# A change to a kernel

A Trainium2 kernel in raw Bass. Each change is traced through the code before it is run; then its result is given, and at the end why.

## The inputs

From the reference program:

~~~python
D_MODEL = 1024
BATCH = 1
SEQ = 512
DEPTH = 2
GRID_W = 64
CTX_LEN = 256
N_EVEN = (DEPTH + 1) // 2
N_ODD = DEPTH // 2
EPS = 1e-6
ROPE_THETA = 10000.0
CONV_K = 5
Q_BLOCK = 128
DN_HEADS = 8
DN_DK = 128
DN_DV = 128
DN_CHUNK = 64
SSD_HEADS = 16
SSD_HEAD_DIM = 64
SSD_GROUPS = 2
SSD_STATE = 128
SSD_CHUNK = 128
SSD_INNER = SSD_HEADS * SSD_HEAD_DIM
DA_HEADS = 8
DA_DIM = 64
MLA_HEADS = 8
MLA_Q_RANK = 512
MLA_KV_RANK = 256
MLA_NOPE = 128
MLA_ROPE = 64
MLA_V = 128
FFN_HIDDEN = ((8 * D_MODEL + 3 * 256 - 1) // (3 * 256)) * 256
DN_QK = DN_HEADS * DN_DK
DN_VW = DN_HEADS * DN_DV
SSD_BC = SSD_GROUPS * SSD_STATE
EV_CONV = 2 * DN_QK + DN_VW + SSD_INNER + 2 * SSD_BC
EV_GATE = DN_VW + SSD_INNER
EV_SMALL = 4 * DN_HEADS + 2 * SSD_HEADS
EV_IN = EV_CONV + EV_GATE + EV_SMALL
EV_CONV_SPLITS = [DN_QK, 2 * DN_QK, 2 * DN_QK + DN_VW, 2 * DN_QK + DN_VW + SSD_INNER, 2 * DN_QK + DN_VW + SSD_INNER + SSD_BC]
EV_MIX = DN_VW + SSD_INNER
DA_QK = DA_HEADS * 2 * DA_DIM
~~~

The reference program's inputs, by name, type and shape:

~~~text
x: float32 [1, 512, 1024]
c: float32 [1, 1024]
ctx: float32 [1, 256, 1024]
c_ctx: float32 [1024]
ada_w: float32 [2, 1024, 6144]
ada_b: float32 [2, 6144]
norm_mix: float32 [2, 1024]
norm_ffn: float32 [2, 1024]
ffn_w_in: float32 [2, 1024, 5632]
ffn_w_out: float32 [2, 2816, 1024]
ev_w_in: float32 [1, 1024, 6720]
ev_conv_w: float32 [1, 5, 4608]
ev_conv_b: float32 [1, 4608]
dn_a_log: float32 [1, 2, 8]
dn_dt_bias: float32 [1, 2, 8]
dn_norm: float32 [1, 128]
ssd_a_log: float32 [1, 2, 16]
ssd_dt_bias: float32 [1, 2, 16]
ssd_d: float32 [1, 16]
ssd_norm: float32 [1, 1024]
ev_w_out: float32 [1, 2048, 1024]
od_w_in: float32 [1, 1024, 3904]
da_q_norm: float32 [1, 64]
da_k_norm: float32 [1, 64]
da_lambda: float32 [1, 4, 64]
da_sub_norm: float32 [1, 128]
mla_q_a_norm: float32 [1, 512]
mla_w_uq: float32 [1, 512, 1536]
mla_kv_a_norm: float32 [1, 256]
mla_w_ukv: float32 [1, 256, 2048]
mla_q_norm: float32 [1, 192]
mla_k_norm: float32 [1, 192]
od_w_out: float32 [1, 2048, 1024]
~~~

## The kernel

This version passes the check below. Parts that the changes do not touch are left out, as marked.

~~~python
import math
from contextlib import ExitStack
import numpy as np
import concourse.bass as bass
from concourse import mybir
P = 128
D = 1024
KD = D // P
LAT = 512
CTX = 256
T = LAT + CTX
HALF = T // 2
# ... lines 13 to 68 left out
ADA_FIRST = 8
# ... lines 70 to 76 stand in the diff
    out = np.zeros((P, C_ALL), np.float32)
# ... lines 78 to 97 left out
def schedule():
    table, slab, use, chunk = {}, 0, 0, 0
    stages = [("in0", 26, 1), ("out0", 8, 0)]
# ... lines 101 to 107 stand in the diff
        slab += n
# ... lines 109 to 115 stand in the diff
SITEMS = ((0, 4), (0, 5), (1, 4), (1, 5), (0, 0), (0, 3), (0, 1), (0, 2), (1, 0), (1, 3), (1, 1), (1, 2))
SUNITS = {0: (0, 0), 1: (0, 1), 2: (1, 0), 3: (1, 1), 4: (0, 2), 6: (0, 3), 7: (0, 4), 8: (0, 5), 9: (1, 2), 10: (1, 3), 11: (1, 4),
          12: (1, 5)}
SFIN = {2: ((0, 4),), 3: ((0, 5),), 4: ((1, 4),), 5: ((1, 5),), 8: ((0, 1),), 9: ((0, 2),), 10: ((0, 0),), 11: ((0, 3),),
# ... lines 120 to 123 left out
SQUARED0 = {r: sum(len(SQUARED[x]) for x in range(1, r)) for r in (1, 2, 3)}
ADDED = {r: [(k, parts) for k, parts in SQUARED[r] if 0 < k < KD - 1] for r in (1, 2, 3)}
# ... lines 126 to 132 stand in the diff
          "ss_su": ("rec_su", 20), "ss_ssum": ("dn_ss", 2), "sd_turn": ("dn_x6", 12), "sd_bc": ("dn_y5", 12), "sd_tok": ("dn_kv", 24),
# ... lines 134 to 144 left out
def small_vectors(a):
    v = np.zeros((P, SMALL), np.float32)
    def put(col, src):
        src = np.asarray(src).reshape(-1, P)
# ... lines 149 to 163 left out
    for col, src in ((V_DAQ, a["da_q_norm"]), (V_DAK, a["da_k_norm"]),
                     (V_MQR, a["mla_q_norm"][:, P:P + 64]), (V_MKR, a["mla_k_norm"][:, P:P + 64])):
# ... lines 166 to 177 left out
def slabs(a):
    S = schedule()
# ... lines 180 to 190 left out
    cols("out0", by_row(a["ev_w_out"][0]), 8, P)
# ... lines 192 to 199 stand in the diff
    cols("qk1", w1, 8, 256)
# ... lines 201 to 210 left out
    gate = np.zeros((P, KD, P), np.float32)
    gate[:, :, 0:64] = w0[:, :, EV_MAIN:EV_IN]
    return out, gate.reshape(P, KD * P)
def ada_blocks(w):
# ... lines 215 to 219 left out
    rows = np.asarray(w).transpose(0, 2, 1).reshape(48, 2, P, D).transpose(0, 2, 1, 3)
# ... lines 221 to 223 left out
def build(nc, a, out, scr):
    f32, f32r = mybir.dt.float32, mybir.dt.float32r
    ALU, ACT, AX = mybir.AluOpType, mybir.ActivationFunctionType, mybir.AxisListType
    ds = bass.ds
    S = schedule()
    whole = ExitStack()
    table = {}
    def sig(name):
        name = SHARED[name][0] if name in SHARED else name
        if name not in table:
            table[name] = whole.enter_context(nc.semaphore(name))
        return table[name]
    def past(name):
        return SHARED[name][1] if name in SHARED else 0
    def tile(stack, name, shape, dt=f32):
        return stack.enter_context(nc.sbuf_tensor(name, [P] + shape, dt))
    with whole:
# ... lines 241 to 246 left out
        raw = [raws[:, j, :] for j in range(2)]
# ... lines 248 to 253 left out
        gone = tile(whole, "gone", [36 * 48])
# ... lines 255 to 258 left out
        ps = whole.enter_context(nc.psum_tensor("ps", [P, 8, 512], f32))
# ... lines 260 to 268 left out
        def banks(b, n, w):
            return ps[:, b:b + n, :].rearrange("p b n -> p (b n)")[:, 0:w]
        def halved(pair):
            return ps[:, 2 * pair:2 * pair + 2, 0:HALF]
        def in_halves(t):
            return t.rearrange("p (x n) -> p x n", x=2)
# ... lines 275 to 277 left out
        Wh = [tile(gemm, f"Wh{j}", [2048], f32r) for j in range(2)]
        Wl = [tile(gemm, f"Wl{j}", [2048], f32r) for j in range(2)]
        with ExitStack() as st:
            Hh, Hl = tile(st, "Hh", [KD, T], f32r), tile(st, "Hl", [KD, T], f32r)
# ... lines 282 to 298 left out
            with ExitStack() as s2:
# ... lines 300 to 306 stand in the diff
                uh, ul = ([tile(s2, f"{n}{j}", [T], f32r) for j in range(2)] for n in ("uh", "ul"))
                tile(s2, "unused", [1024])
# ... lines 309 to 365 left out
        def place(name, kb, shape, dt=f32):
            with ExitStack() as st:
                if kb:
                    tile(st, f"{name}_at", [256 * kb])
                return tile(st, name, shape, dt)
# ... lines 371 to 380 left out
        cbd = place("cbd", 14, [P + NT * 32])
        cbf, dte = cbd[:, 0:P], cbd[:, P:P + NT * 32].rearrange("p (t n) -> p t n", t=NT)
# ... lines 383 to 388 stand in the diff
        das, dak, mkh, mkl, mqh, mql, mrs = ([place(f"{n}{j}", at + (b0, b1)[j], shape, f32r) for j in range(2)] for n, at, b0, b1, shape in (
# ... lines 390 to 402 left out
        def loop(eng, n, body, first=0):
            if n - 1 > first:
                with eng.Fori(first, n - 1) as i:
                    body(i, False)
            body(n - 1, True)
# ... lines 408 to 414 left out
        def wide(t, k=KD, w=256):
            return t[:, 0:k * w].rearrange("p (k n) -> p k n", k=k)
        def load_slab(sp, n, i):
            w = width(n, i)
            sp.wait_ge(sig("slab_lo"), 2 * i + n + 1)
            for x in range(2):
                h = slice(x * w // 2, (x + 1) * w // 2)
                src = a["slabs"][n + 2 * i, :, h] if type(i) is int else \
                    a["slabs"][ds(2 * i + n, 1), :, h].rearrange("a p n -> p (a n)")
                sp.dma_start(raw[n % 2][:, h], src).then_inc(sig(f"slab_in{n % 2}"), 16)
        def width(n, i):
            n = n + 2 * i if type(i) is int else n
            if n == S["lat1"][0] + 3 or S["uq1"][0] <= n < S["ukv1"][0]:
# ... lines 428 to 434 stand in the diff
            if before is not None:
                act.wait_ge(sig("gemm_done"), before)
            nc.scalar.activation(Wh[n % 2][:, 0:w], raw[n % 2][:, 0:w], ACT.Copy).then_inc(sig("slab_hi"), 1)
        def lo_slab(pool, n, i):
            w = width(n, i)
            pool.wait_ge(sig("slab_hi"), 2 * i + n + 1)
            nc.gpsimd.tensor_tensor(Wl[n % 2][:, 0:w], raw[n % 2][:, 0:w], Wh[n % 2][:, 0:w].bitcast(f32),
                                    ALU.subtract).then_inc(sig("slab_lo"), 1)
# ... lines 443 to 461 left out
        def slab_ready(pe, n, i):
            pe.wait_ge(sig("slab_lo"), 2 * i + n + 3)
        def pe_wide(pe, name, k, hh, hl, w, ready=None, r=None):
# ... lines 465 to 479 left out
            def body(i, last, slabs=(0, 1)):
                for jj in slabs:
# ... lines 482 to 484 left out
                    for cc in range(2):
                        lw, ll = wide(Wh[slot], k), wide(Wl[slot], k)
                        ins = product(pe, cc, 2 * i + u0 + jj,
                                      lambda c: (lw[:, c, cc * P:(cc + 1) * P], ll[:, c, cc * P:(cc + 1) * P]),
                                      lambda c, t0, t1: (hh[:, c, t0:t1], hl[:, c, t0:t1]), k, w,
                                      ready=ready if jj == 0 and cc == 0 else None)
# ... lines 491 to 497 stand in the diff
            if r == 2:
                pe.wait_ge(sig("ada_taken"), ADA_ROWED + 32)
# ... lines 500 to 503 left out
        def pe_out(pe, name, r, tokens, w, order=None, arrived=None):
            n0, ns, u0, c0 = S[name]
            def chunk(k, j, **more):
                lw, ll = wide(Wh[(n0 + k) % 2], 16, P), wide(Wl[(n0 + k) % 2], 16, P)
                def ready(s):
# ... lines 509 to 532 left out
        def first_mixed(pe, k, s0, s1):
            n0, ns, u0, c0 = S["out0"]
# ... lines 535 to 542 left out
            product(pe, k, u0 if s0 == 0 else None, lambda c: (lw[:, c, :], ll[:, c, :]), mixed_tokens, 16, T,
# ... lines 544 to 562 stand in the diff
                chunk(k, k, use=u0 + k // 2)
# ... lines 564 to 571 left out
        def normed(pe, r):
            return lambda s: pe.wait_ge(sig(("lo_even", "lo_odd")[s % 2]), 4 * r + s // 2 + 1)
        def pe_rows(pe, name, k, hh, hl):
            n0, ns, u0, c0 = S[name]
            def body(i, last):
# ... lines 577 to 619 left out
            def step(c):
                normed(pe, 0)(c)
                if c == 0:
                    pe.wait_ge(sig("gate_lo"), 1)
                    slab_ready(pe, 0, 0)
                    for cc in range(2):
                        pe.wait_ge(sig(f"gemm_evac{cc}"), 1)
                for cc, (h, l) in enumerate(((wide(Wh[0]), wide(Wl[0])), (wide(gWh, KD, P), wide(gWl, KD, P)))):
                    wh, wl = h[:, c, 0:P], l[:, c, 0:P]
                    for b, _, t0, t1 in EVEN:
                        o = ps[:, 2 * cc + b, 0:HALF]
                        nc.tensor.matmul(o, wh, Hh[:, c, t0:t1], start=(c == 0), stop=False)
                        nc.tensor.matmul(o, wh, Hl[:, c, t0:t1], start=False, stop=False)
                        ins = nc.tensor.matmul(o, wl, Hh[:, c, t0:t1], start=False, stop=(c == KD - 1))
                    if c == KD - 1:
                        ins.then_inc(sig("gates_done" if cc else "gemm_done"), 1)
# ... lines 636 to 981 left out
        UNITS = []
        for first, n, w, span, gain, r in ((0, 8, LAT, 64, V_DAQ, 0), (8, 8, T, 64, V_DAK, 1), (36, 1, T, 64, V_MKR, 3),
                                           (16, 8, LAT, P, V_MQN, None), (24, 4, LAT, 64, V_MQR, 2), (28, 8, T, P, V_MKN, None)):
# ... lines 985 to 1073 left out
        ITEMS = []
        for hh in range(2):
# ... lines 1076 to 1083 left out
        def pe_attention(pe):
# ... lines 1085 to 1144 left out
            def turn(i, first, last):
                for n in range(12):
                    if not (last and n == 11):
                        scores(i, n + 1)
                    two, one = ((i, n - x) if n >= x else (i - 1, n - x + 12) for x in (2, 1))
# ... lines 1150 to 1164 left out
            turned(3, 11, 0)
# ... lines 1166 to 1180 stand in the diff
                if k >= 2:
# ... lines 1182 to 1204 left out
        def pairbank(pair, w):
            return banks(2 * pair, 2, w)
        def act_sums(act, r, w, wides, ready=None, weights=None):
# ... lines 1208 to 1258 left out
        def act_out(act, name, r):
# ... lines 1260 to 1272 left out
            for k in range(KD):
# ... lines 1274 to 1276 left out
                if k in (1, 4):
                    act.wait_ge(sig(f"gemm_evac{k // 4}"), u0 + 5)
                    act_square(act, r, 8 + k // 4)
            hi_slab(act, n0 + 9, 0, before=c0 + 8)
            act_root(act, r, 1)
# ... lines 1282 to 1288 stand in the diff
            for s in range(3):
                hi_slab(act, n0 + s + 1, 0, before=c0 + 2 * s)
# ... lines 1291 to 1305 left out
        def act_stage(act, name, evac, prefetch=True, begun=False):
            n0, ns, _, c0 = S[name]
            def body(i, last, taken=False):
                for jj in range(2):
                    if not (last and jj == 1 and not prefetch) and not (taken and jj == 0):
                        hi_slab(act, n0 + jj + 1, i, before=4 * i + c0 + 2 * jj)
                    if evac:
# ... lines 1313 to 1319 stand in the diff
                act.wait_ge(sig("gemm_done"), 4 * i + c0 + 2 * jj + cc + 1)
# ... lines 1321 to 1328 left out
                nc.scalar.activation(ybuf[cc][:, 0:770], ubuf[cc][:, 0:770], ACT.Copy, scale=vec[:, ds(V_TAP + m, 1)])\
                    .then_inc(sig("tap0"), 1)
# ... lines 1331 to 1514 left out
        def act_ssd(act):
# ... lines 1516 to 1621 left out
            for c in range(8, 16):
# ... lines 1623 to 1632 stand in the diff
            u, per, half, _ = late_chunk(name, i, jj)
            act.wait_ge(sig("late_c"), past("late_c") + 2)
            for c in range(per):
                j = c if per == 2 else jj
# ... lines 1637 to 1669 stand in the diff
                act.wait_ge(sig("at_m"), past("at_m") + 12 * i + n + 1)
# ... lines 1671 to 1845 left out
                    act.sem_inc(sig("gemm_evac1"), 1)
# ... lines 1847 to 1854 left out
        def pool_stage(pool, name, prefetch=True, first=0):
            n0, ns, _, c0 = S[name]
            def body(i, last):
                for jj in range(2):
                    if not (last and jj == 1 and not prefetch):
                        lo_slab(pool, n0 + jj + 1, i)
            loop(pool, ns // 2, body, first)
# ... lines 1862 to 1953 left out
        def pool_ssd(pool):
# ... lines 1955 to 1993 left out
            for i in range(-1, max(SFIN) + 1):
# ... lines 1995 to 2004 left out
# ... lines 2005 to 2010 stand in the diff
# ... lines 2011 to 2015 left out
            nc.gpsimd.tensor_tensor(gWl[:, :], graw[:, :], gWh[:, :].bitcast(f32), ALU.subtract).then_inc(sig("gate_lo"), 1)
# ... lines 2017 to 2019 left out
            pool.wait_ge(sig("lo_even"), 4)
            pool.wait_ge(sig("lo_odd"), 4)
            for j in range(2):
                for e in (0, 514, 772):
                    nc.gpsimd.memset(ubuf[j][:, e:e + 2], 0.0).then_inc(sig("edges"), 1)
# ... lines 2025 to 2034 left out
# ... lines 2035 to 2043 stand in the diff
            pool.wait_ge(sig("at_pv"), past("at_pv") + 45)
            lo_slab(pool, S["out1"][0], 0)
# ... lines 2046 to 2108 left out
        def dve_ada(dve, u, half, j, x):
# ... lines 2110 to 2115 left out
            if x:
                dve.wait_ge(sig("ada_taken"), 2 * u + ADA_TAKEN + 2)
                nc.vector.tensor_tensor(mod[:, :, ds(u + 16, 1)], macc[:, :, j:j + 1],
                                        vec[:, ds(u + 16, 1)].unsqueeze(1).broadcast_to([P, 2, 1]), ALU.add).then_inc(sig("mod_evac"), 1)
        def dve_late(dve, name, i, jj):
            if name not in LATE:
# ... lines 2122 to 2128 stand in the diff
                dve.wait_ge(sig(f"ada_in{j}"), 8 * ADA_FIRST + 16 * (ADA_IN0 - ADA_FIRST) + 16 * half + 16)
# ... lines 2130 to 2136 stand in the diff
            nc.vector.tensor_tensor(mod[:, 0:two, ds(u + 2 * ADA_IN0, per)], macc[:, 0:two, at],
                                    vec[:, ds(u + 2 * ADA_IN0, per)].unsqueeze(1).broadcast_to([P, two, per]), ALU.add)\
                .then_inc(sig("mod_evac"), 1)
        def dve_mod_first(dve, b):
            dve.wait_ge(sig("ada_sum"), b + 1)
            nc.vector.tensor_tensor(mod[:, :, b:b + 9:8], ps[:, 6 + b % 2, 0:4].rearrange("p (c x) -> p x c", x=2),
                                    vec[:, b:b + 9:8].unsqueeze(1).broadcast_to([P, 2, 2]), ALU.add).then_inc(sig("mod_evac"), 1)
# ... lines 2144 to 2420 left out
                nc.vector.tensor_tensor(Wl[n % 2][:, :], raw[n % 2][:, :], Wh[n % 2][:, :].bitcast(f32), ALU.subtract).then_inc(sig("slab_lo"), 1)
# ... lines 2422 to 2471 left out
        def residual(dve, use, pair, layer, part, k, w, cols=None):
            dve.wait_ge(sig("gemm_done"), use)
            c = 48 * layer + 8 * part
            for b, at, t0, t1 in cols or (((0, 0, 0, HALF), (1, 0, HALF, LAT), (1, LAT - HALF, LAT, T)) if w == T else ((0, 0, 0, w),)):
                x = xT[:, ds(k, 1), t0:t1].rearrange("p a t -> p (a t)")
                mod = modc if t0 >= LAT else modl
                ins = nc.vector.scalar_tensor_tensor(x, ps[:, 2 * pair + b, at:at + t1 - t0], mod[:, ds(k + c, 1)], x, ALU.mult, ALU.add)
            ins.then_inc(sig(f"gemm_evac{pair}"), 1)
# ... lines 2480 to 2496 left out
        def dve_out(dve, name, r, layer, w):
            n0, ns, u0, c0 = S[name]
# ... lines 2499 to 2513 left out
# ... lines 2514 to 2520 stand in the diff
# ... lines 2521 to 2528 left out
            def between(k):
                if k < 2:
                    residual_half(dve, 2, 1, 6 + k, k, 0, 5, c0 + 7 + k)
# ... lines 2532 to 2569 stand in the diff
                w, z, e = chunk_width(x), SQUARES.index(x), STORED.index(x)
# ... lines 2571 to 2691 left out
            dve.sem_inc(sig("gemm_evac0"), 1)
            dve.sem_inc(sig("gemm_evac1"), 1)
# ... lines 2694 to 2751 left out
        def sp_stage(sp, name, start=0):
            n0, ns, _, c0 = S[name]
            with sp.Fori(start, ns // 2) as i:
# ... lines 2755 to 2761 stand in the diff
            if b >= 2:
                sp.wait_ge(sig("ada_rows"), b - 1)
            sp.dma_start(ada[b % 2][:, :], a["ada"][b]).then_inc(sig(f"ada_in{b % 2}"), 16)
        def load_ada_turn(sp, u):
# ... lines 2766 to 2769 left out
            sp.dma_start(ada[u % 2][:, 0:D], a["ada"][ADA_FIRST + u // 2, :, (u % 2) * D:(u % 2) * D + D]).then_inc(sig(f"ada_in{u % 2}"), 16)
# ... lines 2771 to 2773 left out
        def sync_program(sp):
# ... lines 2775 to 2894 left out
            for i in range(1, 4):
                for hh in range(2):
# ... lines 2897 to 2904 left out
                    for x in range(2):
# ... lines 2906 to 2912 stand in the diff
            sp.wait_ge(sig("out_done"), past("out_done") + 16 * KD)
# ... lines 2914 to 2974 left out
def kernel(**inputs):
    import concourse.bacc as bacc
# ... lines 2977 to 2983 stand in the diff
              "xT": np.ascontiguousarray(tokens.T).reshape(KD, P, T), "consts": constants(),
              "cond": np.broadcast_to(np.stack([host["c"][0], host["c_ctx"]]), (P, 2, D))}
# ... lines 2986 to 2998 left out
~~~

## The check

Each version is built for the chip and then run in the instruction-level simulator with its race detector on. The run must end, and the outputs must be finite and agree with the reference within bounds. A version can fail by a data race, a semaphore race, a deadlock, NaN or inf, wrong values, a read of memory that it has not written, or a refusal by the build. The simulator fills memory that was never written with NaN and refuses most reads of bytes that still belong to an earlier tile.

## Change 1, to the kernel above

~~~diff
--- before.py
+++ after.py
@@ -70,7 +70,9 @@
 ADA_IN0 = 24
 ADA_TAKEN = 2 + ADA_FIRST
 ADA_ROWED = ADA_TAKEN + 4 * (ADA_IN0 - ADA_FIRST)
-LATE = {"fi00": (0, 2, 0), "fo00": (12, 1, 6), "fi01": (16, 2, 10), "fo01": (32, 1, 18), "fi02": (36, 2, 22)}
+LATE = {"fi01": (0, 1, 0), "fo01": (4, 1, 4), "fi02": (8, 1, 8), "fo02": (12, 1, 12), "fi03": (16, 2, 16), "fo03": (24, 1, 20),
+        "fi04": (28, 2, 24), "fo04": (36, 1, 28), "fi05": (40, 2, 32)}
+BOTH = ("fi01", "fo01", "fi02", "fo02")
 def constants():
     i = np.arange(P)
     lower, upper = i[:, None] <= i[None, :], i[:, None] >= i[None, :]
@@ -101,7 +103,7 @@
     for layer in (0, 1):
         if layer:
             stages += [("qk1", 8, 1), ("lat1", 4, 1), ("dv1", 4, 1), ("uq1", 6, 1), ("ukv1", 8, 1), ("out1", 8, 0)]
-        for g, n in enumerate(GROUPS):
+        for g, n in enumerate(GROUPS[layer]):
             stages += [(f"fi{layer}{g}", n, 1), (f"fo{layer}{g}", 4, 1)]
     for name, n, wide in stages:
         table[name] = (slab, n, use, chunk)
@@ -109,7 +111,7 @@
         chunk += (2 * n if wide else n) - (name == "lat1")
         use += n if wide else n // 2
     return table
-GROUPS = (8, 8, 6)
+GROUPS = ((2, 4, 4, 4, 4, 4), (8, 8, 6))
 ATT_ORDER = (8, 9, 10, 0, 11, 1, 12, 2, 13, 3, 14, 4, 15, 5, 6, 7)
 ORDER = ((4, 5, 0, 1, 2, 3), (5, 4, 3, 2, 1, 0))
 INTRA = (4, 5, 0, 3, 1, 2)
@@ -126,7 +128,9 @@
 ADDED0 = {r: sum(len(ADDED[x]) for x in range(1, r)) for r in (1, 2, 3)}
 SPLIT0 = {r: sum(KD - WHOLE[x] for x in range(1, r)) for r in (1, 2, 3)}
 NORM_OF = {1: (0, 3, V_NFFN), 2: (1, 0, V_NMIX + 8), 3: (1, 3, V_NFFN + 8)}
-SHARED = {"dn_oq": ("graw_in", 16), "out_done": ("x_in0", 16), "kr_in": ("x_in2", 16), "un_hi": ("rstd_ln", 1), "un_lo": ("rstd_done", 1), "uh0": ("sd_in0", 48), "uh1": ("sd_in1", 48), "dn_z": ("gate_exp", 4), "dn_w": ("edges", 6),
+SHARED = {"st_s": ("sq_done", 8), "st_hi": ("sq_used", 8), "st_lo": ("sq_used2", 8), "st_done": ("hi_done", 8), "st_m1": ("mod_done", 8),
+          "st_u": ("lo_even", 4), "st_v": ("lo_odd", 4), "st_sl": ("mdl_shift", 4), "st_hd": ("tap0", 36), "t_b": ("cum_sums", 1),
+          "t_hi": ("cum_ready", 6), "t_lo": ("ld_dz", 32), "dn_oq": ("graw_in", 16), "out_done": ("x_in0", 16), "kr_in": ("x_in2", 16), "un_hi": ("rstd_ln", 1), "un_lo": ("rstd_done", 1), "uh0": ("sd_in0", 48), "uh1": ("sd_in1", 48), "dn_z": ("gate_exp", 4), "dn_w": ("edges", 6),
           "dn_r6": ("gate_hi", 1), "dn_tx0": ("silu_c", 2), "late_c": ("gate_hi", 3), "dn_yy": ("cum_exp", 3), "dn_tx1": ("gate_rows", 1), "dn_qk": ("gates_done", 1),
           "dn_kc": ("gate_turned", 1), "dn_sv": ("gate_step", 26), "dn_ks": ("gate_lo", 1), "dn_kr": ("lam_step", 1),
           "sd_tr": ("dn_tr", 12), "sd_d": ("dn_d", 12), "sd_y": ("dn_kk", 12), "ss_ch": ("rec_ks", 20),
@@ -192,8 +196,8 @@
     cols("out1", by_row(a["od_w_out"][0]), 8, P)
     for layer in range(2):
         fi, fo = by_row(a["ffn_w_in"][layer]).reshape(P, KD, 2, HIDDEN), by_row(a["ffn_w_out"][layer])
-        for g, n in enumerate(GROUPS):
-            c0 = sum(GROUPS[:g])
+        for g, n in enumerate(GROUPS[layer]):
+            c0 = sum(GROUPS[layer][:g])
             for s in range(n):
                 put(S[f"fi{layer}{g}"][0] + s, fi[:, :, :, P * (c0 + s):P * (c0 + s + 1)])
             cols(f"fo{layer}{g}", fo[:, c0:c0 + n], 4, 256)
@@ -300,7 +304,6 @@
                 Gh, Gl = tile(s2, "Gh", [8, T], f32r), tile(s2, "Gl", [8, T], f32r)
                 sgb = [tile(s2, f"sgb{j}", [T]) for j in range(2)]
                 hdb = [tile(s2, f"hdb{j}", [T]) for j in range(2)]
-                adl = tile(s2, "adl", [2, D])
             with ExitStack() as s2:
                 ebuf = [tile(s2, f"ebuf{j}", [T]) for j in range(4)]
                 usq, urs = ([tile(s2, f"{n}{j}", [T]) for j in range(2)] for n in ("usq", "urs"))
@@ -383,6 +386,13 @@
         grows, heads_of = place("grows", 32, [T], f32r), place("heads_of", 72, [32 * 64], f32r)
         MhL, MhC = place("MhL", 32, [16, LAT], f32r), place("MhC", 80, [16, CTX], f32r)
         MlL, MlC = place("MlL", 64, [8, LAT], f32r), place("MlC", 96, [8, CTX], f32r)
+        G0h, G0l = place("G0h", 80, [4, T], f32r), place("G0l", 92, [4, T], f32r)
+        Tb = [tuple(place(f"T{n}{j}", 104 + 12 * j + 6 * x, [4, HALF], f32r) for x, n in enumerate("hl")) for j in range(3)]
+        sg, hd, adl = place("sg", 140, [T]), place("hd", 143, [T]), place("adl", 146, [2, D])
+        first_sum, gate_sum, up_sum = place("first_sum", 154, [HALF])[:, :], gone[:, 0:HALF], gone[:, HALF:T]
+        junk = place("junk", 140, [D])[:, :]
+        weight_sums = {1: place("sum1", 30, [512])[:, :], 3: place("sum3", 14, [512])[:, :], 6: gone[:, T:T + 512]}
+        spare = [place(f"spare{j}", kb, [2, HALF])[:, :, :] for j, kb in enumerate((86, 89, 98, 101))]
         sx = [xT[:, 4 * g:4 * g + 4, :] for g in range(2)]
         sflat = raws[:, :, :].rearrange("p a n -> p (a n)")
         sB, sC = ([sflat[:, 2048 * x + g * T:2048 * x + (g + 1) * T] for g in range(2)] for x in range(2))
@@ -428,7 +438,11 @@
                 return 1024
             if S["ukv1"][0] <= n < S["out1"][0]:
                 return 512
-            return 256 * GROUPS[2] if any(S[f"fo{l}2"][0] <= n < S[f"fo{l}2"][0] + 4 for l in (0, 1)) else 2048
+            for l in (0, 1):
+                for g, m in enumerate(GROUPS[l]):
+                    if S[f"fo{l}{g}"][0] <= n < S[f"fo{l}{g}"][0] + 4:
+                        return 256 * m
+            return 2048
         def hi_slab(act, n, i, before=None):
             w = width(n, i)
             act.wait_ge(sig(f"slab_in{n % 2}"), 32 * i + 32 * (n // 2 + 1))
@@ -491,7 +505,8 @@
             if r:
                 halves()
                 body(0, False, (1,))
-            loop(pe, ns // 2, body, 1 if r else 0)
+            if ns > 2:
+                loop(pe, ns // 2, body, 1 if r else 0)
         def pe_part_sum(pe, r, x):
             t0, t1 = HALVES[r][x]
             o = ps[:, 6 + x, 0:t1 - t0]
@@ -544,19 +559,19 @@
                     ready=lambda s: pe.wait_ge(sig("mix_lo"), past("mix_lo") + s + 1), cols=BY_STREAM,
                     done="gemm_done" if s1 == 16 else None, span=(s0, s1))
         def pe_fo_split(pe):
-            n0, ns, u0, c0 = S["fo02"]
-            first, n = sum(GROUPS[:2]), GROUPS[2]
+            n0, ns, u0, c0 = S["fo05"]
+            first, n = sum(GROUPS[0][:5]), GROUPS[0][5]
             def chunk(k, j, **more):
                 slot = (n0 + k // 2) % 2
                 lw, ll = wide(Wh[slot], n), wide(Wl[slot], n)
                 def ready(s):
                     if j == 0:
                         pe.wait_ge(sig("hid_lo"), first + s + 1)
-                    if (j, s) == (8, 5):
+                    if (j, s) == (8, n - 1):
                         pe_part_sum(pe, 2, 0)
                 at = (k % 2) * P
                 product(pe, k % 2, lhs=lambda c: (lw[:, c, at:at + P], ll[:, c, at:at + P]),
-                        rhs=lambda c, t0, t1: (Gh[:, c, t0:t1], Gl[:, c, t0:t1]), k=n, w=T, ready=ready, **more)
+                        rhs=lambda c, t0, t1: (G0h[:, c, t0:t1], G0l[:, c, t0:t1]), k=n, w=T, ready=ready, **more)
             for k in range(4):
                 if k % 2 == 0:
                     slab_ready(pe, n0 + k // 2, 0)
@@ -1166,15 +1181,70 @@
             output(3, 10, len(groups_of(10)) - 1)
             rest(3, 11)
             output(3, 11, len(groups_of(11)) - 1)
+        HI_ORDER = (0, 1, 4, 2, 3, 5, 6)
+        SLOT = (2, 3, 0, 1, 6, 4, 5)
+        SEVEN = (0, 1, 2, 3, 0, 2, 3)
+        FIRST = S["fi01"][0]
+        def slab_of(x):
+            return S[f"fi0{x // 4 + 1}"][0] + x % 4
+        def piece(t, q):
+            j = SLOT[q]
+            return t[j // 4][:, 512 * (j % 4):512 * (j % 4) + 512]
+        def quarter(n, q):
+            half, rows = {0: (0, 0), 2: (0, 1), 4: (1, 0), 5: (1, 1)}[q]
+            return wide(raw[n % 2])[:, 4 * half:4 * half + 4, P * rows:P * rows + P]
+        def by_k(t):
+            return t.rearrange("p (k n) -> p k n", k=4)
+        def source(n, q):
+            return by_k(weight_sums[q]) if q in weight_sums else quarter(n, q)
+        late_sum = gone[:, 0:T].rearrange("p (k n) -> p k n", k=2)
+        def token_sum(b, j):
+            return late_sum if (b, j) == (1, 3) else spare[j]
+        def seven_tokens(q, k):
+            if q in (1, 2, 3):
+                return tuple(t[:, k, :] for t in Tb[q - 1])
+            c, t0 = {0: (k, 0), 4: (4 + k, 0), 5: (k, HALF), 6: (4 + k, HALF)}[q]
+            return Hh[:, c, t0:t0 + HALF], Hl[:, c, t0:t0 + HALF]
+        def pe_seven(pe, grp):
+            n0, ns, u0, c0 = S[f"fi0{grp}"]
+            for s in range(ns):
+                x = 4 * (grp - 1) + s
+                for q, bank in enumerate(SEVEN):
+                    if q < 6:
+                        pe.wait_ge(sig("st_lo"), past("st_lo") + (6 * x + (q if s else HI_ORDER.index(q)) + 1))
+                    else:
+                        slab_ready(pe, n0 + s, 0)
+                    if q == 0:
+                        pe.wait_ge(sig("gemm_evac0"), u0 + s + 1)
+                    if q == 2:
+                        pe.wait_ge(sig("gemm_evac1"), u0 + s + 1)
+                    if q == 4:
+                        pe.wait_ge(sig("st_m1"), past("st_m1") + x + 1)
+                    if q >= 5:
+                        pe.wait_ge(sig("st_u"), past("st_u") + 4 * x + 2 * q - 8)
+                    if x == 0 and q in (1, 2, 3, 5):
+                        pe.wait_ge(sig("t_lo"), past("t_lo") + (8 if q == 5 else 6))
+                    h, l, o = piece(Wh, q), piece(Wl, q), ps[:, bank, 0:HALF]
+                    for k in range(4):
+                        at = slice(P * k, P * k + P)
+                        th, tl = seven_tokens(q, k)
+                        nc.tensor.matmul(o, h[:, at], th, start=(k == 0), stop=False)
+                        nc.tensor.matmul(o, h[:, at], tl, start=False, stop=False)
+                        ins = nc.tensor.matmul(o, l[:, at], th, start=False, stop=(k == 3))
+                    ins.then_inc(sig("st_done" if q < 5 else "gemm_done"), 1)
         def pe_ffn(pe, layer, w):
             hh, hl = (H1h, H1l) if layer else (Hh, Hl)
-            for grp, n in enumerate(GROUPS):
-                pe_wide(pe, f"fi{layer}{grp}", KD, hh, hl, w, r=None if grp else 2 * layer + 1)
-                first = 22 * layer + sum(GROUPS[:grp])
-                if (layer, grp) == (0, 2):
+            gh, gl = (Gh, Gl) if layer else (G0h, G0l)
+            for grp, n in enumerate(GROUPS[layer]):
+                if layer or not grp:
+                    pe_wide(pe, f"fi{layer}{grp}", KD, hh, hl, w, r=None if grp else 2 * layer + 1)
+                else:
+                    pe_seven(pe, grp)
+                first = 22 * layer + sum(GROUPS[layer][:grp])
+                if (layer, grp) == (0, 5):
                     pe_fo_split(pe)
                 else:
-                    pe_wide(pe, f"fo{layer}{grp}", n, Gh, Gl, w, ready=lambda s: pe.wait_ge(sig("hid_lo"), first + s + 1))
+                    pe_wide(pe, f"fo{layer}{grp}", n, gh, gl, w, ready=lambda s: pe.wait_ge(sig("hid_lo"), first + s + 1))
         def att_arrived(pe, s):
             for k in {0: (0,), 1: (1,), 2: (2,), 4: (3,), 6: (4,), 8: (5,), 10: (6,), 12: (7,)}.get(s, ()):
                 pe.wait_ge(sig("an_sq"), past("an_sq") + k + 1)
@@ -1282,7 +1352,7 @@
             for k in range(KD):
                 act_part_high(act, r, 1, k)
         def act_fo_split(act):
-            n0, ns, u0, c0 = S["fo02"]
+            n0, ns, u0, c0 = S["fo05"]
             def squared(k):
                 act.wait_ge(sig(f"gemm_evac{k % 2}"), u0 + k // 2 + 2)
                 act_square(act, 2, k if k < 4 else 4 + k)
@@ -1313,7 +1383,8 @@
                         evac(i, jj, S[name][2])
             if begun:
                 body(0, False, True)
-            loop(act, ns // 2, body, int(begun))
+            if ns > 2 or not begun:
+                loop(act, ns // 2, body, int(begun))
         def act_in0(act, gates):
             n0, ns, u0, c0 = S["in0"]
             def copy_out(i, jj, cc):
@@ -1623,10 +1694,9 @@
                 mixed_high(c)
         def late_chunk(name, i, jj):
             first, per, call = LATE[name]
-            i = i - 1 if name == "fi00" else i
             return first + per * (2 * i + jj), per, first // 2 + (2 * i + jj if per == 2 else i), call + 2 * i + jj
         def late_taken(name, u):
-            return ADA_ROWED + (2 * u if name in ("fi00", "fo00") else 16 + u)
+            return ADA_ROWED + (2 * u if name in BOTH else 16 + u)
         def act_late(act, name, i, jj):
             if name not in LATE:
                 return
@@ -1637,33 +1707,93 @@
                 act.wait_ge(sig("ada_taken"), late_taken(name, u + c - 1))
                 act.dma_start(adl[:, j, :].unsqueeze(1), a["ada"].rearrange("b p n -> p b n")[:, ds(ADA_IN0 + half, 1), j * D:(j + 1) * D])\
                     .then_inc(sig(f"ada_in{j}"), 16)
+        def act_piece(act, x, q):
+            n, s = slab_of(x), x % 4
+            c0 = S[f"fi0{x // 4 + 1}"][3]
+            if q in (0, 4, 5):
+                act.wait_ge(sig(f"slab_in{n % 2}"), 32 * (n // 2 + 1))
+            else:
+                act.wait_ge(sig("st_s"), past("st_s") + 4 * x + {3: 1, 1: 2, 2: 3, 6: 4}[q])
+            if s and q < 5:
+                act.wait_ge(sig("st_done"), past("st_done") + 5 * x - 4 + q)
+            elif s or q in (2, 3, 5, 6):
+                act.wait_ge(sig("gemm_done"), c0 + 2 * s + q - 6 if s else c0 - 2 if q < 4 else c0)
+            src = source(n, q)
+            nc.scalar.activation(by_k(piece(Wh, q)), src, ACT.Copy).then_inc(sig("st_hi" if q < 6 else "slab_hi"), 1)
+        def act_tokens(act, b, js):
+            for j in js:
+                dst = Hh[:, 2 * b:2 * b + 2, HALF:T] if j == 3 else Tb[j][0][:, 2 * b:2 * b + 2, :]
+                act.wait_ge(sig("t_b"), past("t_b") + 8 * b + (6, 3, 5, 8)[j])
+                nc.scalar.activation(dst, token_sum(b, j), ACT.Copy).then_inc(sig("t_hi"), 1)
+        def act_seven(act, grp):
+            n0, ns, u0, c0 = S[f"fi0{grp}"]
+            for s in range(ns):
+                x = 4 * (grp - 1) + s
+                act_late(act, f"fi0{grp}", s // 2, s % 2)
+                act.wait_ge(sig("st_done"), past("st_done") + 5 * x + 1)
+                nc.scalar.activation(first_sum, ps[:, 0, 0:HALF], ACT.Copy).then_inc(sig("st_m1"), 1)
+                if s + 1 < ns:
+                    for q in range(4):
+                        act_piece(act, x + 1, q)
+                else:
+                    act.wait_ge(sig("st_done"), past("st_done") + 5 * x + 4)
+                    hi_slab(act, n0 + ns, 0)
+                act.wait_ge(sig("gemm_evac0"), u0 + s + 2)
+                nc.scalar.activation(sg[:, 0:HALF], first_sum, ACT.Silu).then_inc(sig("st_sl"), 1)
+                if s + 1 < ns:
+                    act_piece(act, x + 1, 4)
+                    act_piece(act, x + 1, 5)
+                act.wait_ge(sig("gemm_evac1"), u0 + s + 2)
+                nc.scalar.activation(sg[:, HALF:T], gate_sum, ACT.Silu).then_inc(sig("st_sl"), 1)
+                if s + 1 < ns:
+                    act_piece(act, x + 1, 6)
+                act.wait_ge(sig("st_hd"), past("st_hd") + 2 * x + 2)
+                nc.scalar.activation(G0h[:, s, :], hd[:, :], ACT.Copy).then_inc(sig("hid_hi"), 1)
         def act_ffn(act, layer, w):
-            for grp, n in enumerate(GROUPS):
+            gh = Gh if layer else G0h
+            for grp, n in enumerate(GROUPS[layer]):
                 name = f"fi{layer}{grp}"
                 def hidden(i, jj, u0):
+                    gate, prod = (sgb[jj], hdb[jj]) if layer else (sg, hd)
                     act.wait_ge(sig("gemm_done"), 4 * i + S[name][3] + 2 * jj + 1)
                     act.wait_ge(sig("gemm_evac1"), 2 * i + u0 + jj)
-                    by_halves = w == T and not (grp == 0 and jj == 0 and type(i) is int and i == 0)
-                    nc.scalar.activation(in_halves(sgb[jj][:, :]) if by_halves else sgb[jj][:, 0:w], halved(0) if by_halves else pairbank(0, w),
+                    by_halves = w == T and jj
+                    nc.scalar.activation(in_halves(gate[:, :]) if by_halves else gate[:, 0:w], halved(0) if by_halves else pairbank(0, w),
                                          ACT.Silu).then_inc(sig("gemm_evac0"), 1)
+                    if not layer:
+                        act_tokens(act, jj, (1, 2, 0))
                     act.wait_ge(sig("gemm_evac1"), 2 * i + u0 + jj + 2)
-                    nc.scalar.activation(Gh[:, ds(2 * i + jj, 1), 0:w], hdb[jj][:, 0:w].unsqueeze(1), ACT.Copy)\
+                    nc.scalar.activation(gh[:, ds(2 * i + jj, 1), 0:w], prod[:, 0:w].unsqueeze(1), ACT.Copy)\
                         .then_inc(sig("hid_hi"), 1)
-                    if name != "fi00" or type(i) is not int or i:
-                        act_late(act, name, i, jj)
-                    elif jj == 0:
+                    if layer:
+                        return
+                    if jj == 0:
                         act.wait_ge(sig("nq_ld"), 16)
                         act.dma_start(adl[:, :, :], a["cond"]).then_inc(sig("small_in"), 16)
                     else:
                         act.wait_ge(sig("small_in"), 64)
                         for x in range(2):
                             nc.scalar.activation(banks(4 + 2 * x, 2, D), adl[:, x, :], ACT.Silu).then_inc(sig("late_c"), 1)
-                act_stage(act, name, hidden, begun=(grp == 0))
-                if (layer, grp) == (0, 2):
+                        act.wait_ge(sig("gemm_done"), S["fo00"][3])
+                        for b in range(2):
+                            act_tokens(act, b, (3,))
+                if layer or not grp:
+                    act_stage(act, name, hidden, begun=(grp == 0))
+                else:
+                    act_seven(act, grp)
+                if (layer, grp) == (0, 5):
                     act_fo_split(act)
+                elif layer:
+                    act_stage(act, f"fo{layer}{grp}", None, prefetch=grp < 2)
                 else:
-                    act_stage(act, f"fo{layer}{grp}", None if layer else lambda i, jj, u0: act_late(act, f"fo0{grp}", i, jj),
-                              prefetch=not (layer and grp == 2))
+                    def evac(i, jj, u0):
+                        if type(i) is int and (i, jj) == (1, 1):
+                            for q in (0, 1, 4):
+                                act_piece(act, 4 * grp, q)
+                        act_late(act, f"fo0{grp}", i, jj)
+                    act_stage(act, f"fo0{grp}", evac, prefetch=False)
+                    for q in (2, 3, 5, 6):
+                        act_piece(act, 4 * grp, q)
         def act_attention(act):
             def exps(i, n):
                 kind, hh, x = ITEMS[n % 12]
@@ -2005,6 +2135,38 @@
                 scaled(i + 1, 1)
                 for x in SFIN.get(i, ()):
                     gated(x)
+        def pool_piece(pool, x, q):
+            n = slab_of(x)
+            if q < 6:
+                pool.wait_ge(sig("st_hi"), past("st_hi") + (6 * x + HI_ORDER.index(q) + 1 if x % 4 == 0 else 6 * x + q + 1))
+            else:
+                pool.wait_ge(sig("slab_hi"), n + 1)
+            nc.gpsimd.tensor_tensor(by_k(piece(Wl, q)), source(n, q), by_k(piece(Wh, q)).bitcast(f32), ALU.subtract)\
+                .then_inc(sig("st_lo" if q < 6 else "slab_lo"), 1)
+        def pool_tokens(pool, b, js, done):
+            for y, j in enumerate(js):
+                h, l = (Hh[:, 2 * b:2 * b + 2, HALF:T], Hl[:, 2 * b:2 * b + 2, HALF:T]) if j == 3 else \
+                    (Tb[j][0][:, 2 * b:2 * b + 2, :], Tb[j][1][:, 2 * b:2 * b + 2, :])
+                pool.wait_ge(sig("t_hi"), past("t_hi") + done + y + 1)
+                nc.gpsimd.tensor_tensor(l, token_sum(b, j), h.bitcast(f32), ALU.subtract).then_inc(sig("t_lo"), 1)
+        def pool_ffn0(pool):
+            lo_slab(pool, S["fi00"][0] + 1, 0)
+            fo = S["fo00"][0]
+            lo_slab(pool, fo, 0)
+            pool_tokens(pool, 0, (1, 2, 0), 0)
+            pool_tokens(pool, 1, (1, 2, 0), 3)
+            lo_slab(pool, fo + 1, 0)
+            pool_tokens(pool, 0, (3,), 6)
+            pool_tokens(pool, 1, (3,), 7)
+            lo_slab(pool, fo + 2, 0)
+            lo_slab(pool, fo + 3, 0)
+            for grp in range(1, 6):
+                for s in range(4):
+                    for q in HI_ORDER if s == 0 else range(7):
+                        pool_piece(pool, 4 * grp - 4 + s, q)
+                fo = S[f"fo0{grp}"][0]
+                lo_slab(pool, fo, 0)
+                pool_stage(pool, f"fo0{grp}", prefetch=(grp == 5))
         def gpsimd_program(pool):
             pool.sem_inc(sig("slab_lo"), 2)
             nc.gpsimd.memset(ones, 1.0).then_inc(sig("ones_set"), 1)
@@ -2035,9 +2197,7 @@
             pool_ssd(pool)
             lo_slab(pool, S["out0"][0] + 2, 0)
             pool_stage(pool, "out0", first=1)
-            for grp in range(3):
-                pool_stage(pool, f"fi0{grp}")
-                pool_stage(pool, f"fo0{grp}")
+            pool_ffn0(pool)
             for name in ("qk1", "lat1", "dv1", "uq1", "ukv1"):
                 pool_stage(pool, name, prefetch=(name != "ukv1"))
             phase_end(pool, "pool", 9)
@@ -2122,7 +2282,7 @@
                 return
             u, per, half, call = late_chunk(name, i, jj)
             done = 2 + 2 * ADA_IN0 - ADA_FIRST
-            two = 2 if name in ("fi00", "fo00") else 1
+            two = 2 if name in BOTH else 1
             dve.wait_ge(sig("mod_evac"), call + done)
             for c in range(per):
                 j = c if per == 2 else jj
@@ -2130,7 +2290,7 @@
                 for x in range(two):
                     dve.wait_ge(sig("ada_taken"), late_taken(name, u + c) + x)
                     v = adl[:, j, :]
-                    nc.vector.scalar_tensor_tensor(gone[:, 0:D] if x < two - 1 else v, v, 1.0, banks(4 + 2 * x, 2, D), ALU.mult, ALU.mult,
+                    nc.vector.scalar_tensor_tensor(junk if x < two - 1 else v, v, 1.0, banks(4 + 2 * x, 2, D), ALU.mult, ALU.mult,
                                                    accum_out=macc[:, x, j:j + 1]).then_inc(sig("ada_taken"), 1)
             dve.wait_ge(sig("ada_taken"), late_taken(name, u + per))
             at = slice(0, 2) if per == 2 else slice(jj, jj + 1)
@@ -2514,7 +2674,7 @@
             dve_part(dve, r, 0, between)
             dve_part(dve, r, 1)
         def dve_fo_split(dve):
-            n0, ns, u0, c0 = S["fo02"]
+            n0, ns, u0, c0 = S["fo05"]
             dve_gains(dve, 2)
             for k in range(4):
                 residual(dve, c0 + k + 1, k % 2, 0, 5, k, T)
@@ -2532,38 +2692,124 @@
                 if k in (2, 4):
                     dve_added(dve, 2, 4 + k // 2, 1)
             dve_part(dve, 2, 0, between)
+        def dve_tokens(dve, b):
+            def half(c, t0):
+                return tuple(t[:, c + 2 * b:c + 2 * b + 2, t0:t0 + HALF].bitcast(f32) for t in (Hh, Hl))
+            def step(n, after, o, x, y, op, free=None):
+                if after:
+                    dve.wait_ge(sig("t_b"), past("t_b") + 8 * b + after)
+                if b and free:
+                    dve.wait_ge(sig("t_lo"), past("t_lo") + free)
+                nc.vector.tensor_tensor(o, x, y, op).then_inc(sig("t_b"), 1)
+            t = [token_sum(b, j) for j in range(4)]
+            step(1, 0, t[1], *half(4, HALF), ALU.add, 1)
+            step(2, 0, t[2], *half(0, HALF), ALU.add, 2)
+            step(3, 2, t[1], t[1], t[2], ALU.subtract)
+            step(4, 0, t[0], *half(0, 0), ALU.add, 3)
+            step(5, 4, t[2], t[2], t[0], ALU.subtract)
+            step(6, 5, t[0], t[1], t[0], ALU.add)
+            step(7, 0, t[3], *half(4, 0), ALU.add)
+            step(8, 7, t[3], t[3], t[0], ALU.subtract)
+        def dve_sums(dve, x, js):
+            n = slab_of(x)
+            a11, a12, a21, a22 = (quarter(n, q) for q in (0, 4, 2, 5))
+            for j in js:
+                if j == 0:
+                    dve.wait_ge(sig(f"slab_in{n % 2}"), 32 * (n // 2 + 1))
+                    if x:
+                        dve.wait_ge(sig("st_lo"), past("st_lo") + 6 * x)
+                    ins = nc.vector.tensor_tensor(by_k(weight_sums[3]), a21, a22, ALU.add)
+                if j == 1:
+                    dve.wait_ge(sig("st_s"), past("st_s") + 4 * x + 1)
+                    ins = nc.vector.tensor_tensor(by_k(weight_sums[1]), by_k(weight_sums[3]), a11, ALU.subtract)
+                if j == 2:
+                    ins = nc.vector.tensor_tensor(a21, a11, a21, ALU.subtract)
+                if j == 3:
+                    dve.wait_ge(sig("st_s"), past("st_s") + 4 * x + 2)
+                    dve.wait_ge(sig("slab_lo"), n + 2)
+                    ins = nc.vector.tensor_tensor(by_k(weight_sums[6]), a12, by_k(weight_sums[1]), ALU.subtract)
+                ins.then_inc(sig("st_s"), 1)
+        def dve_seven(dve, grp):
+            n0, ns, u0, c0 = S[f"fi0{grp}"]
+            for s in range(ns):
+                x = 4 * (grp - 1) + s
+                more = s + 1 < ns
+                if more:
+                    dve_sums(dve, x + 1, (0, 1, 2))
+                if x == 0:
+                    dve.wait_ge(sig("t_lo"), past("t_lo") + 8)
+                dve.wait_ge(sig("st_m1"), past("st_m1") + x + 1)
+                dve.wait_ge(sig("st_done"), past("st_done") + 5 * x + 2)
+                nc.vector.tensor_tensor(gate_sum, first_sum, ps[:, 1, 0:HALF], ALU.add).then_inc(sig("st_u"), 1)
+                dve.wait_ge(sig("st_done"), past("st_done") + 5 * x + 3)
+                dve.wait_ge(sig("st_u"), past("st_u") + 4 * x + 1)
+                nc.vector.tensor_tensor(up_sum, gate_sum, ps[:, 2, 0:HALF], ALU.add).then_inc(sig("st_u"), 1)
+                if more:
+                    dve_sums(dve, x + 1, (3,))
+                dve.wait_ge(sig("st_done"), past("st_done") + 5 * x + 4)
+                dve.wait_ge(sig("st_u"), past("st_u") + 4 * x + 2)
+                nc.vector.tensor_tensor(hd[:, HALF:T], up_sum, ps[:, 3, 0:HALF], ALU.add).then_inc(sig("st_u"), 1)
+                nc.vector.tensor_tensor(gate_sum, gate_sum, ps[:, 3, 0:HALF], ALU.add).then_inc(sig("st_u"), 1)
+                dve_late(dve, f"fi0{grp}", s // 2, s % 2)
+                dve.wait_ge(sig("st_done"), past("st_done") + 5 * x + 5)
+                nc.vector.tensor_tensor(first_sum, first_sum, ps[:, 0, 0:HALF], ALU.add).then_inc(sig("gemm_evac0"), 1)
+                dve.wait_ge(sig("gemm_done"), c0 + 2 * s + 1)
+                nc.vector.tensor_tensor(hd[:, 0:HALF], up_sum, ps[:, 2, 0:HALF], ALU.add).then_inc(sig("st_v"), 1)
+                dve.wait_ge(sig("st_sl"), past("st_sl") + 2 * x + 1)
+                dve.wait_ge(sig("st_v"), past("st_v") + x + 1)
+                nc.vector.tensor_tensor(hd[:, 0:HALF], hd[:, 0:HALF], sg[:, 0:HALF], ALU.mult).then_inc(sig("st_hd"), 1)
+                dve.wait_ge(sig("gemm_done"), c0 + 2 * s + 2)
+                dve.wait_ge(sig("st_u"), past("st_u") + 4 * x + 4)
+                nc.vector.tensor_tensor(gate_sum, gate_sum, ps[:, 3, 0:HALF], ALU.add).then_inc(sig("gemm_evac1"), 1)
+                dve.wait_ge(sig("st_sl"), past("st_sl") + 2 * x + 2)
+                nc.vector.tensor_tensor(hd[:, HALF:T], hd[:, HALF:T], sg[:, HALF:T], ALU.mult).then_inc(sig("st_hd"), 1)
+                dve.wait_ge(sig("hid_hi"), 2 + x + 1)
+                nc.vector.tensor_tensor(G0l[:, s, :], hd[:, :], G0h[:, s, :].bitcast(f32), ALU.subtract).then_inc(sig("hid_lo"), 1)
         def dve_ffn(dve, layer, w):
-            for grp, n in enumerate(GROUPS):
-                first = 22 * layer + sum(GROUPS[:grp])
+            gh, gl = (Gh, Gl) if layer else (G0h, G0l)
+            for grp, n in enumerate(GROUPS[layer]):
+                first = 22 * layer + sum(GROUPS[layer][:grp])
                 n0, ns, u0, c0 = S[f"fi{layer}{grp}"]
-                def hidden(i, late):
+                def hidden(i):
                     for jj in range(2):
+                        gate, prod = (sgb[jj], hdb[jj]) if layer else (sg, hd)
+                        if not layer:
+                            dve_tokens(dve, jj)
                         dve.wait_ge(sig("gemm_done"), 4 * i + c0 + 2 * jj + 2)
                         dve.wait_ge(sig("gemm_evac0"), 2 * i + u0 + jj + 2)
-                        if w == T and not (grp == 0 and jj == 0 and type(i) is int and i == 0):
-                            ins = nc.vector.tensor_tensor(in_halves(hdb[jj][:, :]), in_halves(sgb[jj][:, :]), halved(1), ALU.mult)
+                        if w == T and jj:
+                            ins = nc.vector.tensor_tensor(in_halves(prod[:, :]), in_halves(gate[:, :]), halved(1), ALU.mult)
                         else:
-                            ins = nc.vector.tensor_tensor(hdb[jj][:, 0:w], sgb[jj][:, 0:w], pairbank(1, w), ALU.mult)
+                            ins = nc.vector.tensor_tensor(prod[:, 0:w], gate[:, 0:w], pairbank(1, w), ALU.mult)
                         ins.then_inc(sig("gemm_evac1"), 1)
                         dve.wait_ge(sig("hid_hi"), 2 * i + first + jj + 1)
-                        nc.vector.tensor_tensor(Gl[:, ds(2 * i + jj, 1), 0:w], hdb[jj][:, 0:w].unsqueeze(1),
-                                                Gh[:, ds(2 * i + jj, 1), 0:w].bitcast(f32), ALU.subtract).then_inc(sig("hid_lo"), 1)
-                        if late:
-                            dve_late(dve, f"fi{layer}{grp}", i, jj)
-                if grp == 0:
-                    hidden(0, False)
-                with dve.Fori(int(grp == 0), n // 2) as i:
-                    hidden(i, not layer)
-                if (layer, grp) == (0, 2):
+                        nc.vector.tensor_tensor(gl[:, ds(2 * i + jj, 1), 0:w], prod[:, 0:w].unsqueeze(1),
+                                                gh[:, ds(2 * i + jj, 1), 0:w].bitcast(f32), ALU.subtract).then_inc(sig("hid_lo"), 1)
+                if layer:
+                    if grp == 0:
+                        hidden(0)
+                    with dve.Fori(int(grp == 0), n // 2) as i:
+                        hidden(i)
+                elif grp == 0:
+                    hidden(0)
+                else:
+                    dve_seven(dve, grp)
+                if (layer, grp) == (0, 5):
                     dve_fo_split(dve)
                     continue
                 n0, ns, u0, c0 = S[f"fo{layer}{grp}"]
-                with dve.Fori(0, 2) as i:
-                    for jj in range(2):
-                        for cc in range(2):
-                            residual(dve, 4 * i + c0 + 2 * jj + cc + 1, cc, layer, 5, 4 * i + 2 * jj + cc, w)
-                        if not layer:
-                            dve_late(dve, f"fo0{grp}", i, jj)
+                if layer:
+                    with dve.Fori(0, 2) as i:
+                        for jj in range(2):
+                            for cc in range(2):
+                                residual(dve, 4 * i + c0 + 2 * jj + cc + 1, cc, layer, 5, 4 * i + 2 * jj + cc, w)
+                    continue
+                for k in range(KD):
+                    residual(dve, c0 + k + 1, k % 2, 0, 5, k, w)
+                    if k == 4:
+                        dve_sums(dve, 4 * grp, (0, 1, 2, 3))
+                    if k % 2:
+                        dve_late(dve, f"fo0{grp}", k // 4, k // 2 % 2)
         def dve_qkv1(dve):
             def squared(x):
                 name, n, cc, kind, m, use, chunk = x
@@ -2755,7 +3001,7 @@
                 for jj in range(2):
                     load_slab(sp, n0 + jj, i)
         def sp_ffn(sp, layer):
-            for grp in range(len(GROUPS)):
+            for grp in range(len(GROUPS[layer])):
                 sp_stage(sp, f"fi{layer}{grp}")
                 sp_stage(sp, f"fo{layer}{grp}")
         def load_ada(sp, b):
@@ -2906,7 +3152,7 @@
                         head_values(sp, i, hh, x)
             sp_stage(sp, "out1", 1)
             sp_ffn(sp, 1)
-            u0 = S[f"fo1{len(GROUPS) - 1}"][2]
+            u0 = S["fo12"][2]
             for k in range(KD):
                 sp.wait_ge(sig(f"gemm_evac{k % 2}"), u0 + k // 2 + 2)
                 sp.dma_start(out[k], xT[:, k, 0:LAT]).then_inc(sig("out_done"), 16)
@@ -2977,7 +3223,7 @@
     from concourse.bass_utils import run_bass_kernel_spmd
     f32 = mybir.dt.float32
     host = {name: np.asarray(v) for name, v in inputs.items()}
-    nc = bacc.Bacc("TRN2", target_bir_lowering=False, num_devices=1)
+    nc = bacc.Bacc("TRN2", target_bir_lowering=False, num_devices=1, dynamic_dma_scratch_size=8192)
     weights, gate_w = slabs(host)
     tokens = np.concatenate([host["x"][0], host["ctx"][0]], axis=0)
     packed = {"slabs": weights, "gate_w": gate_w, "ada": ada_blocks(host["ada_w"]), "small": small_vectors(host),
~~~

### Trace

1. Hunks in order.
- `LATE`, `BOTH`, `GROUPS` per layer: layer 0 becomes (2,4,4,4,4,4).
- `schedule`, `slabs` and `width` follow. `SHARED` gains twelve names.
- `adl` leaves its stack. New places: `G0h/G0l`, `Tb`, `sg`, `hd`, `adl`, `first_sum`, `junk`, `weight_sums`, `spare`. New slices of `gone`.
- PE: `pe_wide` guard, `pe_fo_split` on `fo05`, `pe_seven` on banks 0-3.
- ACT: `act_piece`, `act_tokens`, `act_seven`. Pool: `pool_piece`, `pool_tokens`, `pool_ffn0`. DVE: `dve_tokens`, `dve_sums`, `dve_seven`, `junk` in `dve_late`. SP: group counts.
- The builder's DMA scratch goes to 8192.

2. Layout. `G0h` at 80 holds 4*768*4 = 12 KiB, so 80-92, and `G0l` is 92-104. `Tb` fills 104-140, `sg` 140-143, `hd` 143-146, `adl` 146-154, `first_sum` 154-155.5. If places start where `Wh` starts, Wh0/Wh1/Wl0/Wl1 are 0-32, `Hh` 32-56, `Hl` 56-80, and `G0h` begins exactly after. The old stack reached 80+48+12+8 = 148. Growth is 7.5 KiB and the scratch cut frees 8 KiB, if the scratch was the 16 KiB the Trainium skill's SBUF page gives. The base total is left out, so no sum can be formed.

3. Do the sums hit live weights? `sum3` at 14-16 is Wh1[1536:2048] and `sum1` at 30-32 is the same part of Wl1. `SLOT=(2,3,0,1,6,4,5)` never uses 7. `fo0*` slabs are 512 or 1024 wide. The last full-width user before them is slab 35 (fi00); `dve_sums(dve, 4*grp, ...)` at k=4 follows `gemm_done` c0+5, after fi00's products. Free.

4. Is the algebra right? Tokens: t1=B22-B12, t2=B12-B11, t0=t1+B11, t3=B21-t0. Weights: sum3=A21+A22, sum1=sum3-A11, a21 becomes A11-A21, sum6=A12-sum1. Gate second half: P0+P1+P3+P6. Up second half: P0+P1+P2+P3. Up first half: P0+P1+P2+P5, with t3 negated, so the plus sign is right. Gate first half: P0+P4. These are the Winograd identities. q=5 reads rows k at HALF, where `act_tokens` j=3 put t3; q=6 reads B22, untouched.

5. Token ordering. DVE steps wait t_b 2, 4, 5, 7 for their own writes. ACT waits 3, 5, 6, 8 by j, which match. For b=1, reuse of t1, t2, t0 waits t_lo 1, 2, 3, and Pool's order (1,2,0) gives those. t3 uses `late_sum`. The overwrite of Hh rows 0-3 waits `gemm_done` S["fo00"][3], all of fi00. PE at x=0 waits t_lo 6 for q=1-3 and 8 for q=5.

6. Does `dve_tokens(0)` read `Hl` that DVE itself just wrote, unwaited? The DRAIN does not cover same-engine read-after-write, per the Trainium skill's VectorE page. Step 1 reads c=4,5 and starts with no wait. The writer, `dve_part`, is left out. If its later per-k waits are on high copies that ACT issued after waiting for DVE work behind the c=4,5 writes, they would cover them; this stays open. The b=1 steps read c=6,7 only after a `gemm_done` wait.

7. Cycle at fi00? Pool does lo 35, lo 36, then tokens. Lo 36 needs ACT's hi at jj=1, reached after `act_tokens(0)`, which needs only DVE. DVE's b=1 waits t_lo 1, which Pool supplies after lo 36. PE is independent of that. The chain moves.

8. Piece counts. x=0 (slab 40): ACT order 0,1,4 in fo00's (1,1), then 2,3,5,6 equals `HI_ORDER`. Pool uses the same order, and PE waits index+1. q=2,3 wait c0-2, six fo chunks, so Wh0's last fo slab is done; q=5,6 wait c0. x=1: q<5 waits st_done 5-4+q = q+1, the same product of x=0; q=5 waits c0+1, q=6 c0+2. x=19: fo05's first hi waits st_done 5*19+4, freeing q=2,3, whose Wh0 slots it takes. No mismatch.

9. Sum buffers and raw. j=0 for x+1 waits st_lo 6(x+1): Pool has taken q=0..5 of x. j=3 waits slab_lo n+2, with the initial 2 meaning slab n-1 is low-split, so sum6 is consumed. SP reloads a raw slot on slab n's `slab_lo`, which Pool raises last, at q=6. In fo00 at k=4 that wait needs lo 39; ACT's hi 39 waits only c0+4, already reached.

10. PSUM. Bank 0: q=0 after evac0 u0+s+1, q=4 after st_m1 x+1. Bank 1 is read before evac0. Bank 2: q=5 after st_u 4x+2. Bank 3: q=6 after st_u 4x+4, which covers both reads. Next x's q=2 waits evac1, issued after the final reads of banks 2 and 3. Each group opens with `start=(k == 0)` in its own bank. GpSimd operands are all SBUF.

11. DVE and ACT scratch. `junk` 140-144 covers sg and hd[0:256]. Inside `dve_seven` it runs after the previous hid_hi wait and before evac0, while ACT writes sg only after evac0 u0+s+2. hd[HALF:T], at 144.5, is safe. gate_sum is rewritten after st_sl 2x+2. `spare` lies in rows 2-3 of G0; DVE waits t_lo 8 at x=0, and ACT's row 2 follows st_hd.

12. Late units. BOTH covers u 0-15, so 32 increments, and late_taken(16) = 16+16 agrees. fi03 16-23, fo03 24-27, fi04 28-35, fo04 36-39, fi05 40-47: calls 0-35 contiguous, halves 0-23. ACT's reuse of adl[j] waits for unit u-2, or u-1 with c=1. `late_chunk` no longer shifts fi00, which left the table.

13. Shared names rely on final counts such as lo_even 4, hi_done 8 and ld_dz 32. The printed `normed` and the pool waits of 4 fit r=0 being their only round; the rest is unseen. fi00 with ns=2: the PE and ACT guards and Pool's calls all run exactly two slabs, and SP's Fori(0,1) loads two. Slabs before qk1 number 80, even, so parity holds.

14. Weighing. No printed line yields a fault. The riskiest access is the in-place overwrite of Hh rows 0-3, closed by `act.wait_ge(sig("gemm_done"), S["fo00"][3])`. What remains is step 6's unseen producer and the space total. The forecast is a pass, with a data race as the main alternative.

Verdict before the run: it passes the check (chance of passing: 72 in 100).

### Result

The version passed the check. It also gave the right result on a Trainium2 chip.

## Why change 1 passed

A near version deadlocked:

~~~text
DeadlockException: Deadlock detected!
simulate(): machine quiescent with 53 timeline(s) still parked — deadlock:
  core 0 I-16564: parked on SemWait { wait: SyncWait { sync_type: semaphore, id: 146, ant_name: Some("gemm_evac0"), wait_mode: sem_ge_imm, wait_value: Some(38), wait_reg: None }, receive_overhead_ns: 29 }
  core 0 I-16
~~~

From that version to this one:

~~~diff
--- before.py
+++ after.py
@@ -1730,4 +1730,5 @@
             for s in range(ns):
                 x = 4 * (grp - 1) + s
+                act_late(act, f"fi0{grp}", s // 2, s % 2)
                 act.wait_ge(sig("st_done"), past("st_done") + 5 * x + 1)
                 nc.scalar.activation(first_sum, ps[:, 0, 0:HALF], ACT.Copy).then_inc(sig("st_m1"), 1)
@@ -1749,5 +1750,4 @@
                 act.wait_ge(sig("st_hd"), past("st_hd") + 2 * x + 2)
                 nc.scalar.activation(G0h[:, s, :], hd[:, :], ACT.Copy).then_inc(sig("hid_hi"), 1)
-                act_late(act, f"fi0{grp}", s // 2, s % 2)
         def act_ffn(act, layer, w):
             gh = Gh if layer else G0h
~~~

The riskiest place is the crossing of ACT and DVE inside one hidden chunk. In `dve_seven`, `dve_late(dve, f"fi0{grp}", s // 2, s % 2)` stands before the add that raises `gemm_evac0`. It waits on `ada_in{j}` for the load that `act_late` of the same chunk issues. ACT in turn waits `act.wait_ge(sig("gemm_evac0"), u0 + s + 2)` before its Silu.

The rule comes from the code: each engine takes its own waits in order, so ACT must issue the load before it waits for what DVE raises behind it. `act_late` as the first call of the chunk does this. Of its own waits, `late_c` is raised by ACT itself in `fi00`, and `late_taken(name, u + c - 1)` needs only what DVE has taken before, in setup, in `dve_ada` and in earlier `dve_late` calls, so they close no cycle.

The near version put `act_late` after the `hid_hi` copy. DVE then waits for a load that ACT has not issued, and ACT waits for `gemm_evac0`. The message prints a wait for `gemm_evac0` at 38 and does not name the engine; ACT's wait has this value, and so has PE's `u0 + s + 1` at s = 1, and both depend on the same DVE add. The stages before `fi01` give u0 = 26 + 4 + 2 + 4 = 36, and 36 + 0 + 2 = 38, so the stop is in the first chunk, x = 0. DVE's park on `ada_in0` is likely; the message is cut before it.

The trace in hindsight. The forecast was right. The pass rested on steps 7 to 12 together, but none followed the deciding crossing: step 12 checked when `adl[j]` may be reloaded, not whether the load is issued before ACT's `gemm_evac0` wait. Step 14 named the overwrite of Hh rows 0-3 as the riskiest access, which is a different place. Steps 2, 6 and 13 rested on left-out lines: the space total, the producer of `Hl` and the final counts of shared semaphores. The pass settles that the build found room and that the race detector reported nothing on these. The right result on the chip agrees.

To carry over. When a change places a load issued by one engine and its consumer on another inside the same chunk, list both engines' waits in program order and check that the load is issued before any wait whose increment stands behind the consumer.
